# A change to a kernel

A Trainium2 kernel in raw Bass. Each change is traced through the code before it is run; then its result is given, and at the end why.

## The inputs

From the reference program:

~~~python
D_MODEL = 2048
BATCH = 1
SEQ = 256
DEPTH = 1
HEAD_DIM = 64
A_HEADS = 16
A_KV_HEADS = 4
A_WINDOW = 128
A_BLOCK = 128
B_HEADS = 8
B_BLOCK = 256
B_TOPK = 3
B_QCHUNK = 32
C_HEADS = 8
C_LATENT = 128
IDX_HEADS = 8
IDX_DIM = 32
C_TOPK_MAX = 256
C_QCHUNK = 128
REL_BUCKETS = 32
REL_MAX_DIST = 2048
N_ATTN_HEADS = A_HEADS + B_HEADS + C_HEADS
PEER_HEADS = 8
PEER_KEYS = 128
PEER_N = PEER_KEYS * PEER_KEYS
PEER_QDIM = 256
PEER_TOPK = 16
PEER_TCHUNK = 128
EPS = 1e-6
NEG = -1e30
IN_SPLITS = (A_HEADS * HEAD_DIM, A_KV_HEADS * HEAD_DIM, A_KV_HEADS * HEAD_DIM,
             B_HEADS * HEAD_DIM, B_HEADS * HEAD_DIM, B_HEADS * HEAD_DIM,
             C_HEADS * HEAD_DIM, C_LATENT, IDX_HEADS * IDX_DIM, IDX_DIM, IDX_HEADS,
             D_MODEL, D_MODEL, D_MODEL)
IN_COLS = sum(IN_SPLITS)
kernel_name = "hybrid_gated_swa_moba_dsa_peer"
_drawn_inputs = setup_inputs
def setup_inputs(seed: int = 0) -> dict:
    key = jax.random.key(seed)
    ks = jax.random.split(key, 18)
    def nrm(k, shape, scale):
        return jax.random.normal(k, shape, jnp.float32) * scale
    L = DEPTH
    return {
        "x": nrm(ks[0], (BATCH, SEQ, D_MODEL), 1.0),
        "rel_bias": nrm(ks[1], (REL_BUCKETS, N_ATTN_HEADS), 0.5),
        "g_mix": 1.0 + nrm(ks[2], (L, D_MODEL), 0.02),
        "w_in": nrm(ks[3], (L, D_MODEL, IN_COLS), D_MODEL ** -0.5),
        "a_sinks": nrm(ks[4], (L, A_HEADS), 0.5),
        "c_lat_gain": 1.0 + nrm(ks[5], (L, C_LATENT), 0.02),
        "c_w_uk": nrm(ks[6], (L, C_LATENT, C_HEADS, HEAD_DIM), C_LATENT ** -0.5),
        "c_w_uv": nrm(ks[7], (L, C_LATENT, C_HEADS, HEAD_DIM), C_LATENT ** -0.5),
        "w_br_a": nrm(ks[8], (L, A_HEADS * HEAD_DIM, D_MODEL), (A_HEADS * HEAD_DIM) ** -0.5),
        "w_br_b": nrm(ks[9], (L, B_HEADS * HEAD_DIM, D_MODEL), (B_HEADS * HEAD_DIM) ** -0.5),
        "w_br_c": nrm(ks[10], (L, C_HEADS * HEAD_DIM, D_MODEL), (C_HEADS * HEAD_DIM) ** -0.5),
        "w_out": nrm(ks[11], (L, D_MODEL, D_MODEL), D_MODEL ** -0.5),
        "g_ffn": 1.0 + nrm(ks[12], (L, D_MODEL), 0.02),
        "peer_w_q": nrm(ks[13], (L, D_MODEL, PEER_HEADS * PEER_QDIM), D_MODEL ** -0.5),
        "peer_sub_keys": nrm(ks[14], (L, PEER_HEADS, 2, PEER_KEYS, PEER_QDIM // 2), (PEER_QDIM // 2) ** -0.5),
        "peer_u": nrm(ks[15], (L, PEER_N, D_MODEL), D_MODEL ** -0.5),
        "peer_v": nrm(ks[16], (L, PEER_N, D_MODEL), 0.25),
        "g_final": 1.0 + nrm(ks[17], (D_MODEL,), 0.02),
    }
def setup_inputs(seed=0):
    import zlib
    import numpy as np
    out = dict(_drawn_inputs(seed))
    spreads = {}
    factors = {'a_sinks': 23.462, 'c_lat_gain': 5.347, 'g_ffn': 10.319, 'g_final': 7.969}
    for name, (base, spread) in spreads.items():
        noise = np.random.default_rng([zlib.crc32(name.encode()), seed]).standard_normal(out[name].shape)
        drawn = base * np.exp(spread * noise) if base else spread * noise
        out[name] = __import__('jax').numpy.asarray(drawn.astype(out[name].dtype))
    for name, factor in factors.items():
        out[name] = (out[name] * factor).astype(out[name].dtype)
    return out
~~~

## The kernel

This version passes the check below. Parts that the changes do not touch are left out, as marked.

~~~python
import math
from contextlib import ExitStack
import numpy as np
import concourse.bass as bass
from concourse import mybir
F32 = mybir.dt.float32
FR = mybir.dt.float32r
U32 = mybir.dt.uint32
ALU = mybir.AluOpType
ACT = mybir.ActivationFunctionType
AX = mybir.AxisListType
P = 128
T, D = 256, 2048
NT = T // P
NK = D // P
HD = 64
A_HEADS, A_KV, B_HEADS, C_HEADS = 16, 4, 8, 8
A_WINDOW = 128
LATENT, IDX_HEADS, IDX_DIM = 128, 8, 32
C_TOPK = min(256, T // 4)
BUCKETS, MAX_DIST = 32, 2048
PH, PKEYS, PTOP = 8, 128, 16
EPS = 1e-6
NEG = -1e30
SCALE = HD ** -0.5
IDX_SCALE = (IDX_DIM ** -0.5) * (IDX_HEADS ** -0.5)
TAKEN = -3.0e38
QA = 0
KA = QA + A_HEADS * HD
VA = KA + A_KV * HD
QB = VA + A_KV * HD
KB = QB + B_HEADS * HD
VB = KB + B_HEADS * HD
QC = VB + B_HEADS * HD
CL = QC + C_HEADS * HD
IQ = CL + LATENT
IK = IQ + IDX_HEADS * IDX_DIM
GA = IK + IDX_DIM + IDX_HEADS
GB = GA + D
GC = GB + D
NRAW, NHL = 4, 2
FIRST_COLS = [CL, IK, IQ, IQ + P, KA, KA + P, VA, VA + P] + [KB + P * j for j in range(4)] + [VB + P * j for j in range(4)]
N_FIRST = len(FIRST_COLS)
PAIRS = 16
TURNED = [0, 6, 7, 12, 13, 14, 15]
WIDE = 512
NWIDE = D // WIDE
N_BR = N_FIRST + 4 * PAIRS
N_OUT = N_BR + NK
N_WQ = N_OUT + NK
LOOPS = {"a": (0, 4, QA), "b": (4, 2, QB), "c": (6, 2, QC)}
KT_B, KT_C = 4, 8
V_B, V_C = A_KV * HD, A_KV * HD + B_HEADS * HD
V_COLS = V_C + C_HEADS * HD
LAG = 2
W_INC = 48
RING = 4
NU = NT * PH
def bucket_onehots():
    d = 255 - np.arange(384)
    exact = BUCKETS // 2
    far = np.maximum(d, exact).astype(np.float32)
    large = exact + (np.log(far / np.float32(exact)) / np.float32(math.log(MAX_DIST / exact)) * np.float32(BUCKETS - exact)).astype(np.int32)
    bucket = np.where(d < exact, np.maximum(d, 0), np.minimum(large, BUCKETS - 1))
    out = np.zeros((BUCKETS + 1, 2, 384), np.float32)
    for n, keep in enumerate([(d >= 0) & (d < A_WINDOW), d >= 0]):
        out[np.where(keep, bucket, BUCKETS), n, np.arange(384)] = 1.0
    return out
def build(nc, x, rel_bias, g_mix, w_in, a_sinks, c_lat_gain, c_w_uk, c_w_uv, w_br_a, w_br_b, w_br_c,
          w_out, g_ffn, peer_w_q, peer_sub_keys, peer_u, peer_v, g_final, out):
    ctx = ExitStack()
    K = 1024
    base = 16896
    def at(name, kib, shape, dt=F32):
        return nc.alloc_sbuf_tensor_at(name, shape, dt, offset=base + int(kib * K))
    def sem(name):
        return ctx.enter_context(nc.semaphore(name))
# ... lines 78 to 94 left out
    ident = at("ident", 204.5, [P, P])
    sinkb = at("sinkb", 205, [P, A_HEADS])
    stat = at("stat", 205.0625, [P, 7, 8])
# ... lines 98 to 123 left out
    x1 = at("x1", 96, [P, NT, D])
    gffn = at("gffn", 8, [P, D])
    subk = at("subk", 0, [P, 2 * PH, P])
    h2 = at("h2", 112, [P, NT, D])
    h2T = at("h2T", 128, [P, NK, T])
    sc = at("sc", 144, [P, NU * 2 * PKEYS])
    subkT = at("subkT", 192, [P, 2 * PH, P])
    u_ring = at("u_ring", 0, [P, RING, D])
    v_ring = at("v_ring", 32, [P, RING, D])
    junk = at("junk", 160, [P, D])
    gfin = at("gfin", 168, [P, D])
    diag = at("diag", 176, [P, RING, P])
    sc_w = at("sc_w", 178, [P, 2, PKEYS])
    sc_r = at("sc_r", 179, [P, 2, PKEYS])
    cand = at("cand", 180, [P, PTOP, PTOP])
    cand_r = at("cand_r", 181, [P, PTOP, PTOP])
    pick = at("pick", 182, [P, 2, PTOP, PTOP])
    idx_all = at("idx_all", 184, [P, NU * PTOP], U32)
    gw_all = at("gw_all", 185, [P, NU * PTOP])
    qp_st = at("qp_st", 186, [P, 2, T])
    iota16 = at("iota16", 188, [P, PTOP])
    tv = at("tv", 188.0625, [P, 2, PTOP])
    ti = at("ti", 188.1875, [P, 2, PTOP], U32)
    tif = at("tif", 188.3125, [P, 2, PTOP])
    ts = at("ts", 188.4375, [P, PTOP])
    tp = at("tp", 188.5, [P, PTOP], U32)
    thl = at("thl", 188.5625, [P, 2, PTOP], U32)
    thlf = at("thlf", 188.6875, [P, 2, PTOP])
    esel = at("esel", 188.8125, [P, 2, PTOP])
    eidx = at("eidx", 188.9375, [P, PTOP])
    texp = at("texp", 189, [P, PTOP])
    dots = at("dots", 189.0625, [P, 2, PTOP])
    gel = at("gel", 189.1875, [P, 2, PTOP])
    coef = at("coef", 189.3125, [P, 2, PTOP])
    stage_u = at("stage_u", 189.4375, [P, 2, PTOP], U32)
    stage_v = at("stage_v", 189.5625, [P, 2, PTOP], U32)
    iota_i = at("iota_i", 189.6875, [P, PTOP], mybir.dt.int32)
    tsum = at("tsum", 189.75, [P, 8])
    outst = at("outst", 64, [P, NT, D])
    ps = ctx.enter_context(nc.psum_tensor("ps", [P, 8, 512], F32))
    J, S_BANK, O_BANK, T_BANK, PT_BANK = 0, 2, 4, 5, 6
    bias_dram = nc.dram_tensor("bias_by_distance", (32, 384), F32, kind="Internal")
    onehot_dram = nc.inline_tensor(bucket_onehots(), name="bucket_onehots").ap()
    bias_d = bias_dram.ap()
    bias_full = nc.dram_tensor("bias_by_query", (32, P, T), F32, kind="Internal").ap()
    x_in = sem("x_in")
    const_in = sem("const_in")
    uk_in = sem("uk_in")
# ... lines 172 to 179 left out
    ssq_ok = sem("ssq_ok")
# ... lines 181 to 208 left out
    g_pass = sem("g_pass")
# ... lines 210 to 225 left out
    x1_ok = sem("x1_ok")
# ... lines 227 to 232 left out
    iota_ok = sem("iota_ok")
# ... lines 234 to 238 left out
    idx_ok = sem("idx_ok")
    st_ok = sem("st_ok")
    u_in = [sem(f"u_in{i}") for i in range(RING)]
    v_in = [sem(f"v_in{i}") for i in range(RING)]
    dot_ok = sem("dot_ok")
    arg_ok = sem("arg_ok")
    th_ok = sem("th_ok")
    dg_ok = sem("dg_ok")
    acc_ok = sem("acc_ok")
    fin_in = sem("fin_in")
    o_ok = sem("o_ok")
    out_in = sem("out_in")
    w_in_v = w_in[0].rearrange("(k p) c -> p k c", p=P)
# ... lines 252 to 257 left out
    u_tab, v_tab = peer_u[0], peer_v[0]
    def span(start, size):
        return slice(start, start + size) if isinstance(start, int) else bass.ds(start, size)
    def wait(eng, s, value):
        if not isinstance(value, int) or value > 0:
            eng.wait_ge(s, value)
    def gate_on(eng, s, value, passed):
        if isinstance(value, int):
            return wait(eng, s, value)
        eng.wait_ge(s, value)
        eng.sem_inc(passed, 1)
    def attention_bodies(eng, body):
        for kind, (first, bodies, _) in LOOPS.items():
# ... lines 271 to 276 left out
    def peeled(eng, count, body):
        body(0)
        with eng.Fori(1, count) as i:
            body(i)
# ... lines 281 to 286 left out
    def _(sp):
        for t in range(NT):
            sp.dma_start(xin[:, t, :], x_v[:, t, :]).then_inc(x_in, 16)
        for n, c in enumerate(FIRST_COLS):
            wait(sp, lo_done, n - NRAW + 1)
            sp.dma_start(raw[:, n % NRAW], w_in_v[:, :, c:c + P]).then_inc(raw_in[n % NRAW], W_INC)
        def body(kind, i, b):
            qcol = LOOPS[kind][2]
            cols = [2 * P * i + qcol, 2 * P * i + (qcol + P)]
            cols += [2 * P * b + (g + P * par) for par in range(2) for g in (GA, GB, GC)]
            for j, c in enumerate(cols):
                sp.wait_ge(lo_done, 8 * b + (N_FIRST + j - NRAW + 1))
                sp.dma_start(raw[:, j % NRAW], w_in_v[:, :, span(c, P)]).then_inc(raw_in[j % NRAW], W_INC)
        attention_bodies(sp, body)
        def branch(i):
            for j in range(NRAW):
                sp.wait_ge(lo_done, NRAW * i + (N_BR + j - NRAW + 1))
                for v, k0, k1 in br_v:
                    sp.dma_start(raw[:, j, k0:k1], v[:, :, span(P * NRAW * i + P * j, P)]).then_inc(raw_in[j], W_INC // 3)
        peeled(sp, NK // NRAW, branch)
        def project(i):
            for j in range(NRAW):
                sp.wait_ge(lo_done, NRAW * i + (N_OUT + j - NRAW + 1))
                sp.dma_start(raw_wide[:, j], w_out_v[:, NRAW * j:NRAW * (j + 1), span(WIDE * i, WIDE)]).then_inc(raw_in[j], W_INC)
        project(0)
        sp.wait_ge(m_mul, NK)
        sp.dma_start(x1[:, :, :], x_v).then_inc(x1_in, 16)
        sp.dma_start(gffn[:, :], g_ffn.to_broadcast([P, D])).then_inc(x1_in, 16)
        sp.dma_start(subk[:, :, :], peer_sub_keys[0].rearrange("h s k d -> k (h s) d")).then_inc(sk_in, 16)
        with sp.Fori(1, NK // NRAW) as i:
            project(i)
        for j in range(NRAW):
            sp.wait_ge(lo_done, N_WQ + j - NRAW + 1)
            sp.dma_start(raw[:, j], w_q_v[:, :, P * j:P * j + P]).then_inc(raw_in[j], W_INC)
        with sp.Fori(1, NK // NRAW) as i:
            for j in range(NRAW):
                sp.wait_ge(blk_done, NRAW * i + (N_WQ + j - NRAW + 1))
                sp.dma_start(raw[:, j], w_q_v[:, :, bass.ds(P * NRAW * i + P * j, P)]).then_inc(raw_in[j], W_INC)
        sp.wait_ge(x1_ok, NWIDE)
        sp.dma_start(gfin[:, :], g_final.rearrange("(a d) -> a d", a=1).to_broadcast([P, D])).then_inc(fin_in, 16)
        for t in range(NT):
            sp.wait_ge(o_ok, t + 1)
            sp.dma_start(out_v[:, t, :], outst[:, t, :]).then_inc(out_in, 16)
        sp.wait_ge(out_in, 16 * NT)
    @block.gpsimd
    def _(pool):
        nc.gpsimd.memset(ident[:, :], 0.0).then_inc(ident_ok, 1)
        pool.wait_ge(ident_ok, 1)
        nc.gpsimd.affine_select(out=ident[:, :], in_=ident[:, :], compare_op=ALU.not_equal, fill=1.0, base=0,
                                pattern=[[-1, P]], channel_multiplier=1).then_inc(ident_ok, 1)
        def load_bias(g):
            pool.dma_start(bias_st[:, g % 2], bias_full[2 * g:2 * g + 2].rearrange("h p s -> p h s")).then_inc(b_in[g % 2], 16)
# ... lines 339 to 346 left out
        src = bass.AP(bias_d.tensor, P - 1, [[3 * P, 32], [-1, P], [1, T]])
# ... lines 348 to 364 left out
        def merge(i):
            for j in range(NRAW):
                m = NRAW * i + j
                wait(pool, m_lo, m - NRAW + 1)
                pool.wait_ge(m_mul, m + 1)
                nc.gpsimd.tensor_tensor(mtmp[:, j % 2, 0], mtmp[:, j % 2, 0], mtmp[:, j % 2, 1], ALU.add).then_inc(m_sum, 1)
                pool.wait_ge(m_sum, 2 * m + 1)
                nc.gpsimd.tensor_tensor(msum[:, j], mtmp[:, j % 2, 0], mtmp[:, j % 2, 2], ALU.add).then_inc(m_sum, 1)
        peeled(pool, NK // NRAW, merge)
        pool.wait_ge(x1_ok, NWIDE)
        nc.gpsimd.iota(iota_i[:, :], pattern=[[1, PTOP]], base=0, channel_multiplier=0).then_inc(iota_ok, 1)
        def phase(c, par, u_on=True, v_on=True):
            staged = 0
            if isinstance(c, int):
                staged = min(c, NU - 1) + 1 + max(0, c - LAG + 1)
            else:
                staged = 2 * c + (2 - LAG)
            if u_on:
                pool.wait_ge(idx_ok, c + 1)
                nc.gpsimd.tensor_copy(stage_u[:, par], idx_all[:, span(PTOP * c, PTOP)]).then_inc(st_ok, 1)
            if v_on:
                nc.gpsimd.tensor_copy(stage_v[:, par], idx_all[:, span(PTOP * c - PTOP * LAG, PTOP)]).then_inc(st_ok, 1)
            pool.wait_ge(st_ok, staged)
            for k in range(PTOP):
                if u_on:
                    gate_on(pool, dot_ok, PTOP * c + (k - RING + 1), g_pass)
                    pool.indirect_dma_start(u_ring[:, k % RING], None, u_tab,
                                            bass.IndirectOffsetOnAxis(ap=stage_u[:, par, k:k + 1], axis=0)).then_inc(u_in[k % RING], 16)
                if v_on:
                    gate_on(pool, acc_ok, PTOP * c + (k - RING + 1 - PTOP * LAG), g_pass)
                    pool.indirect_dma_start(v_ring[:, k % RING], None, v_tab,
                                            bass.IndirectOffsetOnAxis(ap=stage_v[:, par, k:k + 1], axis=0)).then_inc(v_in[k % RING], 16)
        for c in range(LAG):
            phase(c, c % 2, v_on=False)
        for c in range(LAG, LAG + 2):
            phase(c, c % 2)
        with pool.Fori((LAG + 2) // 2, NU // 2) as i:
            for par in range(2):
                phase(2 * i + par, par)
        for c in range(NU, NU + LAG):
            phase(c, c % 2, u_on=False)
    @block.scalar
    def _(act):
        act.dma_start(gain_rows[0:NK, :], g_mix[0].rearrange("(k p) -> k p", p=P)).then_inc(const_in, 16)
        act.dma_start(gain_rows[NK:NK + 1, :], c_lat_gain).then_inc(const_in, 16)
        act.dma_start(onehot[:, :, :], onehot_dram).then_inc(const_in, 16)
        act.dma_start(relx[0:BUCKETS, :], rel_bias).then_inc(const_in, 16)
        act.dma_start(sinkb[:, :], a_sinks.to_broadcast([P, A_HEADS])).then_inc(const_in, 16)
        act.dma_start(w_uk[:, :], c_w_uk[0].rearrange("c h d -> c (h d)")).then_inc(uk_in, 16)
        act.dma_start(w_uv[:, :], c_w_uv[0].rearrange("c h d -> c (h d)")).then_inc(uk_in, 16)
# ... lines 415 to 418 left out
        def root(q, cols):
            act.wait_ge(ve_ok, q + 1)
            nc.scalar.activation(stat[:, q, 4:4 + cols], stat[:, q, 2:2 + cols], ACT.Sqrt).then_inc(rt_ok, 1)
# ... lines 422 to 531 left out
            def hi(j):
                high(n0, j)
# ... lines 534 to 589 left out
        def exps_of(u):
            act.wait_ge(top_ok, u + 1)
            nc.scalar.activation(texp[:, :], texp[:, :], ACT.Exp, accum_out=tsum[:, 0:1]).then_inc(ex_ok, 1)
        def tanh_of(u):
            act.wait_ge(arg_ok, u + 1)
            nc.scalar.activation(gel[:, 1], gel[:, 0], ACT.Tanh, scale=math.sqrt(2.0 / math.pi)).then_inc(th_ok, 1)
        sc_by_tile = sc[:, :].rearrange("p (t r) -> p t r", t=NT)
        for w in range(2 * PH):
            act.wait_ge(blk_done, N_WQ + w + 1)
            wait(act, s2_pe, w - 1)
            nc.scalar.activation(qp_st[:, w % 2], ps[:, J + w % 2, 0:T], ACT.Copy).then_inc(qp_ev, 1)
            act.wait_ge(s2_pe, w + 1)
            nc.scalar.activation(sc_by_tile[:, :, PKEYS * w:PKEYS * w + PKEYS], ps[:, S_BANK + w % 2, 0:2 * PKEYS].rearrange("p (t k) -> p t k", t=NT),
                                 ACT.Copy).then_inc(s2_ev, 1)
            if w in (1, 3, 5):
                exps_of(w // 2)
        tanh_of(0)
        with act.Fori(LAG, NU - 1) as c:
            exps_of(c + 1)
            tanh_of(c - 1)
        def out_norm(t):
            act.wait_ge(acc_ok, PTOP * PH * (t + 1))
            nc.scalar.activation(outst[:, t], ps[:, 4 * t:4 * t + 4, :], ACT.Square, accum_out=stat[:, 5 + t, 0:1]).then_inc(ssq_ok, 1)
            root(5 + t, 1)
        out_norm(0)
        tanh_of(NU - 2)
        tanh_of(NU - 1)
        out_norm(1)
    @block.vector
    def _(dve):
        def mean_root(q, cols, count):
            s = stat[:, q]
            dve.wait_ge(ssq_ok, q + 1)
            nc.vector.tensor_scalar(s[:, 2:2 + cols], s[:, 0:cols], 1.0 / count, EPS, ALU.mult, ALU.add).then_inc(ve_ok, 1)
            dve.wait_ge(rt_ok, q + 1)
            nc.vector.reciprocal(s[:, 6:6 + cols], s[:, 4:4 + cols])
            dve.drain()
            nc.vector.tensor_tensor(s[:, 4:4 + cols], s[:, 6:6 + cols], s[:, 6:6 + cols], ALU.mult)
            dve.drain()
            nc.vector.tensor_tensor(s[:, 4:4 + cols], s[:, 4:4 + cols], s[:, 2:2 + cols], ALU.mult)
            dve.drain()
            nc.vector.tensor_scalar(s[:, 4:4 + cols], s[:, 4:4 + cols], -0.5, 1.5, ALU.mult, ALU.add)
            dve.drain()
            nc.vector.tensor_tensor(s[:, 6:6 + cols], s[:, 6:6 + cols], s[:, 4:4 + cols], ALU.mult)
            dve.drain()
# ... lines 635 to 773 left out
        for c in range(NWIDE):
# ... lines 775 to 778 left out
            cols = x1[:, :, WIDE * c:WIDE * (c + 1)]
            nc.vector.tensor_tensor(cols, cols, ps[:, 2 * (c % 2):2 * (c % 2) + 2, :], ALU.add).then_inc(x1_ok, 1)
            if not last_one:
                low(NRAW * c + N_OUT, 5)
        for t in range(NT):
            mean_root(3 + t, 1, D)
            nc.vector.scalar_tensor_tensor(out=h2[:, t], in0=x1[:, t], scalar=stat[:, 3 + t, 6:7], in1=gffn[:, :],
                                           op0=ALU.mult, op1=ALU.mult).then_inc(h2_ok, 1)
        dve.wait_ge(iota_ok, 1)
        nc.vector.tensor_copy(iota16[:, :], iota_i[:, :])
        def pick_experts(u):
            nc.vector.tensor_copy(sc_w[:, :, :], sc[:, span(2 * PKEYS * u, 2 * PKEYS)].rearrange("p (s k) -> p s k", s=2))
            dve.drain()
            for s in range(2):
                nc.vector.max(tv[:, s, 0:8], sc_w[:, s])
            dve.drain()
            for s in range(2):
                nc.vector.max_index(ti[:, s, 0:8], tv[:, s, 0:8], sc_w[:, s])
                nc.vector.match_replace(sc_r[:, s], tv[:, s, 0:8], sc_w[:, s], TAKEN)
            dve.drain()
            for s in range(2):
                nc.vector.max(tv[:, s, 8:16], sc_r[:, s])
            dve.drain()
            for s in range(2):
                nc.vector.max_index(ti[:, s, 8:16], tv[:, s, 8:16], sc_r[:, s])
            nc.vector.tensor_tensor(cand[:, :, :], tv[:, 0].unsqueeze(2).to_broadcast([P, PTOP, PTOP]),
                                    tv[:, 1].unsqueeze(1).to_broadcast([P, PTOP, PTOP]), ALU.add)
            dve.drain()
            flat, flat_r = cand[:, :, :].rearrange("p a b -> p (a b)"), cand_r[:, :, :].rearrange("p a b -> p (a b)")
            nc.vector.max(ts[:, 0:8], flat)
            nc.vector.tensor_copy(tif[:, :, :], ti[:, :, :])
            dve.drain()
            nc.vector.max_index(tp[:, 0:8], ts[:, 0:8], flat)
            nc.vector.match_replace(flat_r, ts[:, 0:8], flat, TAKEN)
            dve.drain()
            nc.vector.max(ts[:, 8:16], flat_r)
            dve.drain()
            nc.vector.max_index(tp[:, 8:16], ts[:, 8:16], flat_r)
            nc.vector.tensor_scalar(texp[:, :], ts[:, :], ts[:, 0:1], None, ALU.subtract).then_inc(top_ok, 1)
            dve.drain()
            nc.vector.tensor_scalar(thl[:, 0], tp[:, :], 4, None, ALU.logical_shift_right)
            nc.vector.tensor_scalar(thl[:, 1], tp[:, :], PTOP - 1, None, ALU.bitwise_and)
            dve.drain()
            nc.vector.tensor_copy(thlf[:, :, :], thl[:, :, :])
            dve.drain()
            for s in range(2):
                nc.vector.tensor_tensor(pick[:, s], thlf[:, s].unsqueeze(2).to_broadcast([P, PTOP, PTOP]),
                                        iota16[:, :].unsqueeze(1).to_broadcast([P, PTOP, PTOP]), ALU.is_equal)
            dve.drain()
            for s in range(2):
                nc.vector.tensor_tensor(pick[:, s], pick[:, s], tif[:, s].unsqueeze(1).to_broadcast([P, PTOP, PTOP]), ALU.mult)
            dve.drain()
            nc.vector.tensor_reduce(esel[:, :, :], pick[:, :, :, :], AX.X, ALU.add)
            dve.drain()
            nc.vector.scalar_tensor_tensor(out=eidx[:, :], in0=esel[:, 0], scalar=float(PKEYS), in1=esel[:, 1], op0=ALU.mult, op1=ALU.add)
            dve.drain()
            nc.vector.tensor_copy(idx_all[:, span(PTOP * u, PTOP)], eidx[:, :]).then_inc(idx_ok, 1)
            dve.wait_ge(ex_ok, u + 1)
            nc.vector.reciprocal(tsum[:, 1:2], tsum[:, 0:1])
            dve.drain()
            nc.vector.tensor_scalar(gw_all[:, span(PTOP * u, PTOP)], texp[:, :], tsum[:, 1:2], 0.5, ALU.mult, ALU.mult)
        def dot(u, par, tile, k):
            dve.wait_ge(u_in[k % RING], 16 * (PTOP // RING) * u + 16 * (k // RING + 1))
            nc.vector.tensor_tensor_reduce(out=u_ring[:, k % RING], in0=u_ring[:, k % RING], in1=h2[:, tile], scale=1.0, scalar=0.0,
                                           op0=ALU.mult, op1=ALU.add, accum_out=dots[:, par, k:k + 1]).then_inc(dot_ok, 1)
        def diagonal(u, par, k):
            wait(dve, acc_ok, PTOP * u + (k - RING + 1))
            nc.vector.tensor_scalar(diag[:, k % RING], ident[:, :], coef[:, par, k:k + 1], None, ALU.mult).then_inc(dg_ok, 1)
        def coefficients(u, par):
            d = dots[:, par]
            dve.drain()
            nc.vector.tensor_tensor(gel[:, 0], d, d, ALU.mult)
            dve.drain()
            nc.vector.tensor_scalar(gel[:, 0], gel[:, 0], 0.044715, 1.0, ALU.mult, ALU.add)
            dve.drain()
            nc.vector.tensor_tensor(gel[:, 0], gel[:, 0], d, ALU.mult).then_inc(arg_ok, 1)
            dve.wait_ge(th_ok, u + 1)
            nc.vector.scalar_tensor_tensor(out=coef[:, par], in0=gel[:, 1], scalar=1.0, in1=d, op0=ALU.add, op1=ALU.mult)
            dve.drain()
            nc.vector.tensor_tensor(coef[:, par], coef[:, par], gw_all[:, span(PTOP * u, PTOP)], ALU.mult)
            dve.drain()
        def phase(c, par, tile, top=True, dots_on=True, weights=True):
            if top:
                pick_experts(c + 1)
            for k in range(PTOP):
                if dots_on:
                    dot(c, par, tile, k)
                if not isinstance(c, int) or c >= LAG:
                    diagonal(c - LAG, par, k)
            if weights:
                coefficients(c - 1, 1 - par)
        def out_norm(t):
            dve.wait_ge(fin_in, 16)
            mean_root(5 + t, 1, D)
            nc.vector.scalar_tensor_tensor(out=outst[:, t], in0=ps[:, 4 * t:4 * t + 4, :].rearrange("p a b -> p (a b)"),
                                           scalar=stat[:, 5 + t, 6:7], in1=gfin[:, :], op0=ALU.mult, op1=ALU.mult).then_inc(o_ok, 1)
        dve.wait_ge(s2_ev, 2)
        dve.drain()
        pick_experts(0)
        dve.wait_ge(s2_ev, 4)
        phase(0, 0, 0, weights=False)
        dve.wait_ge(s2_ev, 6)
        phase(1, 1, 0)
        dve.wait_ge(s2_ev, 8)
        phase(2, 0, 0)
        dve.wait_ge(s2_ev, 2 * PH)
        phase(3, 1, 0)
        with dve.Fori(2, PH // 2) as i:
            for par in range(2):
                phase(2 * i + par, par, 0)
        with dve.Fori(PH // 2, NU // 2 - 1) as i:
            for par in range(2):
                phase(2 * i + par, par, 1)
        phase(NU - 2, 0, 1)
        out_norm(0)
        phase(NU - 1, 1, 1, top=False)
        phase(NU, 0, 1, top=False, dots_on=False)
        phase(NU + 1, 1, 1, top=False, dots_on=False, weights=False)
        out_norm(1)
    @block.tensor
    def _(pe):
        PRODUCTS = ((0, 0), (0, 1), (1, 0))
        w_parts, act_parts, mg_parts = (w_hi, w_lo), (act_hi, act_lo), (mg_hi, mg_lo)
        w_wide = [w[:, :, :, :].rearrange("p s (a b) c -> p s a (b c)", b=WIDE // P) for w in w_parts]
        def by_column(out_ap, slot, k0, k1, waits=None):
            for k in range(k0, k1):
                if waits is not None:
                    waits(k)
                for m, (wp, ap) in enumerate(PRODUCTS):
# ... lines 908 to 1070 left out
        def queries(i):
            for j in range(NRAW):
# ... lines 1073 to 1078 left out
                pe.wait_ge(qp_ev, w + 1)
                wait(pe, s2_ev, NRAW * i + (j - 1))
                for t in range(NT):
                    last = nc.tensor.matmul(ps[:, S_BANK + j % 2, P * t:P * t + P], qp_st[:, j % 2, P * t:P * t + P],
                                            subkT[:, span(w, 1)], start=True, stop=True)
                last.then_inc(s2_pe, 1)
        peeled(pe, NK // NRAW, queries)
        pe.wait_ge(s2_ev, 2 * PH)
        def add_rows(u, t, last_u=False):
            for k in range(PTOP):
                pe.wait_ge(v_in[k % RING], 16 * (PTOP // RING) * u + 16 * (k // RING + 1))
                pe.wait_ge(dg_ok, PTOP * u + (k + 1))
                for c in range(4):
                    last = nc.tensor.matmul(ps[:, 4 * t + c, :], diag[:, k % RING], v_ring[:, k % RING, 512 * c:512 * c + 512],
                                            start=False, stop=(last_u and k == PTOP - 1))
                last.then_inc(acc_ok, 1)
        for t in range(NT):
            for c in range(4):
                nc.tensor.matmul(ps[:, 4 * t + c, :], ident[:, :], x1[:, t, 512 * c:512 * c + 512], start=True, stop=False)
            with pe.Fori(PH // 2 * t, PH // 2 * (t + 1) - 1) as i:
                for par in range(2):
                    add_rows(2 * i + par, t)
            add_rows(PH * (t + 1) - 2, t)
            add_rows(PH * (t + 1) - 1, t, last_u=True)
_INS = ["x", "rel_bias", "g_mix", "w_in", "a_sinks", "c_lat_gain", "c_w_uk", "c_w_uv", "w_br_a", "w_br_b", "w_br_c",
        "w_out", "g_ffn", "peer_w_q", "peer_sub_keys", "peer_u", "peer_v", "g_final"]
def kernel(**inputs):
# ... lines 1106 to 1111 left out
    for name in _INS:
        a = _np.ascontiguousarray(inputs[name])
        arrays[f"in_{name}"] = a
        args.append(nc.dram_tensor(f"in_{name}", a.shape, _mybir.dt.from_np(a.dtype), kind="ExternalInput").ap())
    args.append(nc.dram_tensor("out_0", (1, T, D), F32, kind="ExternalOutput").ap())
# ... lines 1117 to 1120 left out
~~~

## The check

Each version is built for the chip and then run in the instruction-level simulator with its race detector on. The run must end, and the outputs must be finite and agree with the reference within bounds. A version can fail by a data race, a semaphore race, a deadlock, NaN or inf, wrong values, a read of memory that it has not written, or a refusal by the build. The simulator fills memory that was never written with NaN and refuses most reads of bytes that still belong to an earlier tile. The race detector takes semaphore waits and drains, with what follows from them, as order. Queue order serves between TensorE's matmuls and transposes, except in the row-tile case below; on another engine it does not order a compute instruction's write after an earlier compute instruction's read, whatever the distance. It also counts as data races, when nothing orders them, two engines on one PSUM bank and 32-partition quadrant, reads included; two matmuls from different row tiles of one tiling mode into one bank and quadrant; and two Pool instructions in which different Q7 cores both read or both write the same 16 partitions, the cores being counted from each operand's start partition. A wait on an engine's compute instruction covers its earlier compute instructions. Most reads of SBUF or PSUM bytes last written under another tensor's name are refused, padding included.

## Change 1, to the kernel above

~~~diff
--- before.py
+++ after.py
@@ -52,7 +52,9 @@
 KT_B, KT_C = 4, 8
 V_B, V_C = A_KV * HD, A_KV * HD + B_HEADS * HD
 V_COLS = V_C + C_HEADS * HD
-LAG = 2
+PICKS = PH * PTOP
+GTOK = 4
+GROUPS = P // GTOK
 W_INC = 48
 RING = 4
 NU = NT * PH
@@ -124,47 +126,55 @@
     x1 = at("x1", 96, [P, NT, D])
     gffn = at("gffn", 8, [P, D])
     subk = at("subk", 0, [P, 2 * PH, P])
-    h2 = at("h2", 112, [P, NT, D])
-    h2T = at("h2T", 128, [P, NK, T])
+    ct = at("ct", 0, [P, PKEYS, T])
+    h2T = at("h2T", 16, [P, NK, T])
+    qp_st = at("qp_st", 32, [P, 2, T])
+    subkT = at("subkT", 112, [P, 2 * PH, P])
+    junk = at("junk", 120, [P, D])
+    h2 = at("h2", 128, [P, NT, D])
     sc = at("sc", 144, [P, NU * 2 * PKEYS])
-    subkT = at("subkT", 192, [P, 2 * PH, P])
-    u_ring = at("u_ring", 0, [P, RING, D])
-    v_ring = at("v_ring", 32, [P, RING, D])
-    junk = at("junk", 160, [P, D])
-    gfin = at("gfin", 168, [P, D])
-    diag = at("diag", 176, [P, RING, P])
-    sc_w = at("sc_w", 178, [P, 2, PKEYS])
-    sc_r = at("sc_r", 179, [P, 2, PKEYS])
-    cand = at("cand", 180, [P, PTOP, PTOP])
-    cand_r = at("cand_r", 181, [P, PTOP, PTOP])
-    pick = at("pick", 182, [P, 2, PTOP, PTOP])
-    idx_all = at("idx_all", 184, [P, NU * PTOP], U32)
-    gw_all = at("gw_all", 185, [P, NU * PTOP])
-    qp_st = at("qp_st", 186, [P, 2, T])
-    iota16 = at("iota16", 188, [P, PTOP])
-    tv = at("tv", 188.0625, [P, 2, PTOP])
-    ti = at("ti", 188.1875, [P, 2, PTOP], U32)
-    tif = at("tif", 188.3125, [P, 2, PTOP])
-    ts = at("ts", 188.4375, [P, PTOP])
-    tp = at("tp", 188.5, [P, PTOP], U32)
-    thl = at("thl", 188.5625, [P, 2, PTOP], U32)
-    thlf = at("thlf", 188.6875, [P, 2, PTOP])
-    esel = at("esel", 188.8125, [P, 2, PTOP])
-    eidx = at("eidx", 188.9375, [P, PTOP])
-    texp = at("texp", 189, [P, PTOP])
-    dots = at("dots", 189.0625, [P, 2, PTOP])
-    gel = at("gel", 189.1875, [P, 2, PTOP])
-    coef = at("coef", 189.3125, [P, 2, PTOP])
-    stage_u = at("stage_u", 189.4375, [P, 2, PTOP], U32)
-    stage_v = at("stage_v", 189.5625, [P, 2, PTOP], U32)
-    iota_i = at("iota_i", 189.6875, [P, PTOP], mybir.dt.int32)
-    tsum = at("tsum", 189.75, [P, 8])
-    outst = at("outst", 64, [P, NT, D])
+    u_ring = at("u_ring", 160, [P, RING, D])
+    sc_w = at("sc_w", 192, [P, 2, PKEYS])
+    sc_r = at("sc_r", 193, [P, 2, PKEYS])
+    cand = at("cand", 194, [P, PTOP, PTOP])
+    iota_i = at("iota_i", 194, [P, P], mybir.dt.int32)
+    cand_r = at("cand_r", 195, [P, PTOP, PTOP])
+    pick = at("pick", 196, [P, 2, PTOP, PTOP])
+    idx_all = at("idx_all", 198, [P, NU * PTOP], U32)
+    cw_all = at("cw_all", 199, [P, NU * PTOP])
+    key_all = at("key_all", 200, [P, 2, NU * PTOP])
+    tv = at("tv", 202.0625, [P, 2, PTOP])
+    ti = at("ti", 202.1875, [P, 2, PTOP], U32)
+    tif = at("tif", 202.3125, [P, 2, PTOP])
+    ts = at("ts", 202.4375, [P, PTOP])
+    tp = at("tp", 202.5, [P, PTOP], U32)
+    thl = at("thl", 202.5625, [P, 2, PTOP], U32)
+    thlf = at("thlf", 202.6875, [P, 2, PTOP])
+    esel = at("esel", 202.8125, [P, 2, PTOP])
+    eidx = at("eidx", 202.9375, [P, PTOP])
+    texp = at("texp", 203, [P, PTOP])
+    dots = at("dots", 203.0625, [P, 2, PTOP])
+    gel = at("gel", 203.1875, [P, 2, PTOP])
+    coef = at("coef", 203.3125, [P, 2, PTOP])
+    stage_u = at("stage_u", 203.4375, [P, 2, PTOP], U32)
+    tsum = at("tsum", 203.75, [P, 8])
+    pickT = at("pickT", 205.46875, [P, 3, P])
+    iota_f = at("iota_f", 206.96875, [P, P])
+    one1 = at("one1", 144, [P, 2, GTOK, PKEYS])
+    one2 = at("one2", 148, [P, 2, GTOK, PKEYS])
+    v_hi = at("v_hi", 128, [P, NHL, D], FR)
+    v_lo = at("v_lo", 144, [P, NHL, D], FR)
+    c_hi = at("c_hi", 192, [P, NHL, T], FR)
+    c_lo = at("c_lo", 194, [P, NHL, T], FR)
+    gfin = at("gfin", 196, [P, D])
+    x1f = at("x1f", 0, [P, NT, D])
+    outst = at("outst", 16, [P, NT, D])
     ps = ctx.enter_context(nc.psum_tensor("ps", [P, 8, 512], F32))
     J, S_BANK, O_BANK, T_BANK, PT_BANK = 0, 2, 4, 5, 6
     bias_dram = nc.dram_tensor("bias_by_distance", (32, 384), F32, kind="Internal")
     onehot_dram = nc.inline_tensor(bucket_onehots(), name="bucket_onehots").ap()
     bias_d = bias_dram.ap()
+    x1_d = nc.dram_tensor("x1_kept", (P, NT, D), F32, kind="Internal").ap()
     bias_full = nc.dram_tensor("bias_by_query", (32, P, T), F32, kind="Internal").ap()
     x_in = sem("x_in")
     const_in = sem("const_in")
@@ -239,12 +249,23 @@
     idx_ok = sem("idx_ok")
     st_ok = sem("st_ok")
     u_in = [sem(f"u_in{i}") for i in range(RING)]
-    v_in = [sem(f"v_in{i}") for i in range(RING)]
     dot_ok = sem("dot_ok")
     arg_ok = sem("arg_ok")
     th_ok = sem("th_ok")
-    dg_ok = sem("dg_ok")
+    cw_ok = sem("cw_ok")
+    x1_out = sem("x1_out")
+    pk_pe = sem("pk_pe")
+    pk_ev = sem("pk_ev")
+    oh_ok = sem("oh_ok")
+    c_pe = sem("c_pe")
+    c_ev = sem("c_ev")
+    v_in = [sem(f"v_in{i}") for i in range(RING)]
+    vh_ok = sem("vh_ok")
+    vl_ok = sem("vl_ok")
     acc_ok = sem("acc_ok")
+    fin_pe = sem("fin_pe")
+    res_in = sem("res_in")
+    sum_ok = sem("sum_ok")
     fin_in = sem("fin_in")
     o_ok = sem("o_ok")
     out_in = sem("out_in")
@@ -318,12 +339,29 @@
         for j in range(NRAW):
             sp.wait_ge(lo_done, N_WQ + j - NRAW + 1)
             sp.dma_start(raw[:, j], w_q_v[:, :, P * j:P * j + P]).then_inc(raw_in[j], W_INC)
+        sp.wait_ge(x1_ok, NWIDE)
+        sp.dma_start(x1_d, x1[:, :, :]).then_inc(x1_out, 16)
         with sp.Fori(1, NK // NRAW) as i:
             for j in range(NRAW):
                 sp.wait_ge(blk_done, NRAW * i + (N_WQ + j - NRAW + 1))
                 sp.dma_start(raw[:, j], w_q_v[:, :, bass.ds(P * NRAW * i + P * j, P)]).then_inc(raw_in[j], W_INC)
-        sp.wait_ge(x1_ok, NWIDE)
+        v_blocks = v_tab.rearrange("(b p) d -> b p d", p=P)
+        def load_v(n, slot):
+            sp.dma_start(u_ring[:, slot], v_blocks[n] if isinstance(n, int) else v_blocks[bass.ds(n, 1)].rearrange("b p d -> (b p) d")).then_inc(v_in[slot], 16)
+        for j in range(RING):
+            sp.wait_ge(dot_ok, NU * PTOP - RING + 1 + j)
+            load_v(j, j)
+        def stream(i0, i1):
+            with sp.Fori(i0, i1) as i:
+                for j in range(RING):
+                    sp.wait_ge(vl_ok, RING * i + (j - RING + 1))
+                    load_v(RING * i + j, j)
+        half = PKEYS // RING // 2
+        stream(1, half)
+        sp.wait_ge(vl_ok, RING * (half - 1))
         sp.dma_start(gfin[:, :], g_final.rearrange("(a d) -> a d", a=1).to_broadcast([P, D])).then_inc(fin_in, 16)
+        sp.dma_start(x1f[:, :, :], x1_d).then_inc(res_in, 16)
+        stream(half, PKEYS // RING)
         for t in range(NT):
             sp.wait_ge(o_ok, t + 1)
             sp.dma_start(out_v[:, t, :], outst[:, t, :]).then_inc(out_in, 16)
@@ -372,37 +410,20 @@
                 nc.gpsimd.tensor_tensor(msum[:, j], mtmp[:, j % 2, 0], mtmp[:, j % 2, 2], ALU.add).then_inc(m_sum, 1)
         peeled(pool, NK // NRAW, merge)
         pool.wait_ge(x1_ok, NWIDE)
-        nc.gpsimd.iota(iota_i[:, :], pattern=[[1, PTOP]], base=0, channel_multiplier=0).then_inc(iota_ok, 1)
-        def phase(c, par, u_on=True, v_on=True):
-            staged = 0
-            if isinstance(c, int):
-                staged = min(c, NU - 1) + 1 + max(0, c - LAG + 1)
-            else:
-                staged = 2 * c + (2 - LAG)
-            if u_on:
-                pool.wait_ge(idx_ok, c + 1)
-                nc.gpsimd.tensor_copy(stage_u[:, par], idx_all[:, span(PTOP * c, PTOP)]).then_inc(st_ok, 1)
-            if v_on:
-                nc.gpsimd.tensor_copy(stage_v[:, par], idx_all[:, span(PTOP * c - PTOP * LAG, PTOP)]).then_inc(st_ok, 1)
-            pool.wait_ge(st_ok, staged)
+        nc.gpsimd.iota(iota_i[:, :], pattern=[[1, P]], base=0, channel_multiplier=0).then_inc(iota_ok, 1)
+        def phase(c, par):
+            pool.wait_ge(idx_ok, c + 1)
+            nc.gpsimd.tensor_copy(stage_u[:, par], idx_all[:, span(PTOP * c, PTOP)]).then_inc(st_ok, 1)
+            pool.wait_ge(st_ok, c + 1)
             for k in range(PTOP):
-                if u_on:
-                    gate_on(pool, dot_ok, PTOP * c + (k - RING + 1), g_pass)
-                    pool.indirect_dma_start(u_ring[:, k % RING], None, u_tab,
-                                            bass.IndirectOffsetOnAxis(ap=stage_u[:, par, k:k + 1], axis=0)).then_inc(u_in[k % RING], 16)
-                if v_on:
-                    gate_on(pool, acc_ok, PTOP * c + (k - RING + 1 - PTOP * LAG), g_pass)
-                    pool.indirect_dma_start(v_ring[:, k % RING], None, v_tab,
-                                            bass.IndirectOffsetOnAxis(ap=stage_v[:, par, k:k + 1], axis=0)).then_inc(v_in[k % RING], 16)
-        for c in range(LAG):
-            phase(c, c % 2, v_on=False)
-        for c in range(LAG, LAG + 2):
-            phase(c, c % 2)
-        with pool.Fori((LAG + 2) // 2, NU // 2) as i:
+                gate_on(pool, dot_ok, PTOP * c + (k - RING + 1), g_pass)
+                pool.indirect_dma_start(u_ring[:, k % RING], None, u_tab,
+                                        bass.IndirectOffsetOnAxis(ap=stage_u[:, par, k:k + 1], axis=0)).then_inc(u_in[k % RING], 16)
+        phase(0, 0)
+        phase(1, 1)
+        with pool.Fori(1, NU // 2) as i:
             for par in range(2):
                 phase(2 * i + par, par)
-        for c in range(NU, NU + LAG):
-            phase(c, c % 2, u_on=False)
     @block.scalar
     def _(act):
         act.dma_start(gain_rows[0:NK, :], g_mix[0].rearrange("(k p) -> k p", p=P)).then_inc(const_in, 16)
@@ -601,20 +622,52 @@
             act.wait_ge(s2_pe, w + 1)
             nc.scalar.activation(sc_by_tile[:, :, PKEYS * w:PKEYS * w + PKEYS], ps[:, S_BANK + w % 2, 0:2 * PKEYS].rearrange("p (t k) -> p t k", t=NT),
                                  ACT.Copy).then_inc(s2_ev, 1)
-            if w in (1, 3, 5):
+            if w in (1, 3):
                 exps_of(w // 2)
-        tanh_of(0)
-        with act.Fori(LAG, NU - 1) as c:
-            exps_of(c + 1)
+            if w == 8:
+                tanh_of(0)
+                exps_of(2)
+        def picks_turned(tile):
+            act.wait_ge(pk_pe, tile + 1)
+            nc.scalar.activation(pickT[:, :, :], ps[:, 5, 0:3 * P].rearrange("p (a t) -> p a t", a=3), ACT.Copy).then_inc(pk_ev, 1)
+        def matrices(G, par, tok):
+            act.wait_ge(c_pe, G + 1)
+            nc.scalar.activation(ct[:, :, span(tok, GTOK)], ps[:, 6 + par].rearrange("p (t i) -> p i t", t=GTOK), ACT.Copy).then_inc(c_ev, 1)
+        with act.Fori(3, PH) as c:
+            tanh_of(c - 2)
+            exps_of(c)
+        tanh_of(PH - 2)
+        exps_of(PH)
+        act.wait_ge(x1_out, 16)
+        def phase(c):
             tanh_of(c - 1)
-        def out_norm(t):
-            act.wait_ge(acc_ok, PTOP * PH * (t + 1))
-            nc.scalar.activation(outst[:, t], ps[:, 4 * t:4 * t + 4, :], ACT.Square, accum_out=stat[:, 5 + t, 0:1]).then_inc(ssq_ok, 1)
+            if not isinstance(c, int) or c < NU - 1:
+                exps_of(c + 1)
+            if isinstance(c, int) and c == PH:
+                picks_turned(0)
+            for q in range(4):
+                matrices(GTOK * c + (q - GTOK * PH), q % 2, PTOP * c + (GTOK * q - PTOP * PH))
+        phase(PH)
+        with act.Fori(PH + 1, NU - 1) as c:
+            phase(c)
+        phase(NU - 1)
+        tanh_of(NU - 1)
+        picks_turned(1)
+        with act.Fori(0, GROUPS // 2) as i:
+            for par in range(2):
+                matrices(2 * i + (GROUPS + par), par, 2 * GTOK * i + (GTOK * par + P))
+        act.wait_ge(c_ev, NT * GROUPS)
+        def high_v(i):
+            for j in range(RING):
+                act.wait_ge(v_in[j], 16 * i + 16)
+                wait(act, acc_ok, RING * i + (j - NHL + 1))
+                nc.scalar.activation(v_hi[:, j % NHL], u_ring[:, j], ACT.Copy)
+                nc.scalar.activation(c_hi[:, j % NHL], ct[:, span(RING * i + j, 1)], ACT.Copy).then_inc(vh_ok, 1)
+        peeled(act, PKEYS // RING, high_v)
+        for t in range(NT):
+            act.wait_ge(sum_ok, t + 1)
+            nc.scalar.activation(outst[:, t], x1f[:, t], ACT.Square, accum_out=stat[:, 5 + t, 0:1]).then_inc(ssq_ok, 1)
             root(5 + t, 1)
-        out_norm(0)
-        tanh_of(NU - 2)
-        tanh_of(NU - 1)
-        out_norm(1)
     @block.vector
     def _(dve):
         def mean_root(q, cols, count):
@@ -785,7 +838,7 @@
             nc.vector.scalar_tensor_tensor(out=h2[:, t], in0=x1[:, t], scalar=stat[:, 3 + t, 6:7], in1=gffn[:, :],
                                            op0=ALU.mult, op1=ALU.mult).then_inc(h2_ok, 1)
         dve.wait_ge(iota_ok, 1)
-        nc.vector.tensor_copy(iota16[:, :], iota_i[:, :])
+        nc.vector.tensor_copy(iota_f[:, :], iota_i[:, :])
         def pick_experts(u):
             nc.vector.tensor_copy(sc_w[:, :, :], sc[:, span(2 * PKEYS * u, 2 * PKEYS)].rearrange("p (s k) -> p s k", s=2))
             dve.drain()
@@ -823,60 +876,68 @@
             dve.drain()
             for s in range(2):
                 nc.vector.tensor_tensor(pick[:, s], thlf[:, s].unsqueeze(2).to_broadcast([P, PTOP, PTOP]),
-                                        iota16[:, :].unsqueeze(1).to_broadcast([P, PTOP, PTOP]), ALU.is_equal)
+                                        iota_f[:, 0:PTOP].unsqueeze(1).to_broadcast([P, PTOP, PTOP]), ALU.is_equal)
             dve.drain()
             for s in range(2):
                 nc.vector.tensor_tensor(pick[:, s], pick[:, s], tif[:, s].unsqueeze(1).to_broadcast([P, PTOP, PTOP]), ALU.mult)
             dve.drain()
             nc.vector.tensor_reduce(esel[:, :, :], pick[:, :, :, :], AX.X, ALU.add)
             dve.drain()
+            nc.vector.tensor_copy(key_all[:, :, span(PTOP * u, PTOP)], esel[:, :, :])
             nc.vector.scalar_tensor_tensor(out=eidx[:, :], in0=esel[:, 0], scalar=float(PKEYS), in1=esel[:, 1], op0=ALU.mult, op1=ALU.add)
             dve.drain()
             nc.vector.tensor_copy(idx_all[:, span(PTOP * u, PTOP)], eidx[:, :]).then_inc(idx_ok, 1)
             dve.wait_ge(ex_ok, u + 1)
             nc.vector.reciprocal(tsum[:, 1:2], tsum[:, 0:1])
             dve.drain()
-            nc.vector.tensor_scalar(gw_all[:, span(PTOP * u, PTOP)], texp[:, :], tsum[:, 1:2], 0.5, ALU.mult, ALU.mult)
+            nc.vector.tensor_scalar(cw_all[:, span(PTOP * u, PTOP)], texp[:, :], tsum[:, 1:2], 0.5, ALU.mult, ALU.mult)
         def dot(u, par, tile, k):
             dve.wait_ge(u_in[k % RING], 16 * (PTOP // RING) * u + 16 * (k // RING + 1))
             nc.vector.tensor_tensor_reduce(out=u_ring[:, k % RING], in0=u_ring[:, k % RING], in1=h2[:, tile], scale=1.0, scalar=0.0,
                                            op0=ALU.mult, op1=ALU.add, accum_out=dots[:, par, k:k + 1]).then_inc(dot_ok, 1)
-        def diagonal(u, par, k):
-            wait(dve, acc_ok, PTOP * u + (k - RING + 1))
-            nc.vector.tensor_scalar(diag[:, k % RING], ident[:, :], coef[:, par, k:k + 1], None, ALU.mult).then_inc(dg_ok, 1)
+        def gelu_argument(u, par):
+            d = dots[:, par]
+            dve.drain()
+            nc.vector.tensor_tensor(gel[:, 0], d, d, ALU.mult)
+            dve.drain()
+            nc.vector.tensor_scalar(gel[:, 0], gel[:, 0], 0.044715, 1.0, ALU.mult, ALU.add)
+            dve.drain()
+            nc.vector.tensor_tensor(gel[:, 0], gel[:, 0], d, ALU.mult).then_inc(arg_ok, 1)
         def coefficients(u, par):
-            d = dots[:, par]
-            dve.drain()
-            nc.vector.tensor_tensor(gel[:, 0], d, d, ALU.mult)
-            dve.drain()
-            nc.vector.tensor_scalar(gel[:, 0], gel[:, 0], 0.044715, 1.0, ALU.mult, ALU.add)
-            dve.drain()
-            nc.vector.tensor_tensor(gel[:, 0], gel[:, 0], d, ALU.mult).then_inc(arg_ok, 1)
             dve.wait_ge(th_ok, u + 1)
-            nc.vector.scalar_tensor_tensor(out=coef[:, par], in0=gel[:, 1], scalar=1.0, in1=d, op0=ALU.add, op1=ALU.mult)
-            dve.drain()
-            nc.vector.tensor_tensor(coef[:, par], coef[:, par], gw_all[:, span(PTOP * u, PTOP)], ALU.mult)
-            dve.drain()
-        def phase(c, par, tile, top=True, dots_on=True, weights=True):
-            if top:
-                pick_experts(c + 1)
+            nc.vector.scalar_tensor_tensor(out=coef[:, par], in0=gel[:, 1], scalar=1.0, in1=dots[:, par], op0=ALU.add, op1=ALU.mult)
+            dve.drain()
+            w = cw_all[:, span(PTOP * u, PTOP)]
+            nc.vector.tensor_tensor(w, coef[:, par], w, ALU.mult).then_inc(cw_ok, 1)
+        def one_hot(G, par, tok, m):
+            if m == 0:
+                wait(dve, c_pe, G - 1)
+                nc.vector.tensor_tensor(one2[:, par], iota_f[:, :].unsqueeze(1).to_broadcast([P, GTOK, P]),
+                                        pickT[:, 1, span(tok, GTOK)].unsqueeze(2).to_broadcast([P, GTOK, P]), ALU.is_equal)
+            last = nc.vector.tensor_scalar(one1[:, par, m], iota_f[:, :], pickT[:, 0, span(tok, 1)], pickT[:, 2, span(tok, 1)],
+                                           ALU.is_equal, ALU.mult)
+            if m == GTOK - 1:
+                last.then_inc(oh_ok, 1)
+        def phase(c, par, tile, top=True):
+            first = isinstance(c, int) and c == 0
             for k in range(PTOP):
-                if dots_on:
-                    dot(c, par, tile, k)
-                if not isinstance(c, int) or c >= LAG:
-                    diagonal(c - LAG, par, k)
-            if weights:
-                coefficients(c - 1, 1 - par)
-        def out_norm(t):
-            dve.wait_ge(fin_in, 16)
-            mean_root(5 + t, 1, D)
-            nc.vector.scalar_tensor_tensor(out=outst[:, t], in0=ps[:, 4 * t:4 * t + 4, :].rearrange("p a b -> p (a b)"),
-                                           scalar=stat[:, 5 + t, 6:7], in1=gfin[:, :], op0=ALU.mult, op1=ALU.mult).then_inc(o_ok, 1)
+                if k == 0 and not first:
+                    gelu_argument(c - 1, 1 - par)
+                dot(c, par, tile, k)
+                if k == 0 and not first:
+                    coefficients(c - 1, 1 - par)
+                if k == 0 and top:
+                    pick_experts(c + 1)
+                if k == 0 and isinstance(c, int) and c == PH:
+                    dve.wait_ge(pk_ev, 1)
+                if tile == 1:
+                    q = k // GTOK
+                    one_hot(GTOK * c + (q - GTOK * PH), q % 2, PTOP * c + (k - PTOP * PH), k % GTOK)
         dve.wait_ge(s2_ev, 2)
         dve.drain()
         pick_experts(0)
         dve.wait_ge(s2_ev, 4)
-        phase(0, 0, 0, weights=False)
+        phase(0, 0, 0)
         dve.wait_ge(s2_ev, 6)
         phase(1, 1, 0)
         dve.wait_ge(s2_ev, 8)
@@ -886,15 +947,34 @@
         with dve.Fori(2, PH // 2) as i:
             for par in range(2):
                 phase(2 * i + par, par, 0)
-        with dve.Fori(PH // 2, NU // 2 - 1) as i:
+        for c in (PH, PH + 1):
+            phase(c, c % 2, 1)
+        with dve.Fori(PH // 2 + 1, PH - 1) as i:
             for par in range(2):
                 phase(2 * i + par, par, 1)
         phase(NU - 2, 0, 1)
-        out_norm(0)
         phase(NU - 1, 1, 1, top=False)
-        phase(NU, 0, 1, top=False, dots_on=False)
-        phase(NU + 1, 1, 1, top=False, dots_on=False, weights=False)
-        out_norm(1)
+        gelu_argument(NU - 1, 1)
+        coefficients(NU - 1, 1)
+        dve.wait_ge(pk_ev, 2)
+        with dve.Fori(0, GROUPS // 2) as i:
+            for par in range(2):
+                for m in range(GTOK):
+                    one_hot(2 * i + (GROUPS + par), par, 2 * GTOK * i + (GTOK * par + m), m)
+        with dve.Fori(0, PKEYS // RING) as i:
+            for j in range(RING):
+                dve.wait_ge(vh_ok, RING * i + (j + 1))
+                nc.vector.tensor_tensor(c_lo[:, j % NHL], ct[:, span(RING * i + j, 1)].rearrange("p a t -> p (a t)"),
+                                        c_hi[:, j % NHL].bitcast(F32), ALU.subtract)
+                nc.vector.tensor_tensor(v_lo[:, j % NHL], u_ring[:, j], v_hi[:, j % NHL].bitcast(F32), ALU.subtract).then_inc(vl_ok, 1)
+        dve.wait_ge(res_in, 16)
+        dve.wait_ge(fin_in, 16)
+        for t in range(NT):
+            dve.wait_ge(fin_pe, t + 1)
+            nc.vector.tensor_tensor(x1f[:, t], x1f[:, t], ps[:, 4 * t:4 * t + 4, :].rearrange("p a b -> p (a b)"), ALU.add).then_inc(sum_ok, 1)
+            mean_root(5 + t, 1, D)
+            nc.vector.scalar_tensor_tensor(out=outst[:, t], in0=x1f[:, t], scalar=stat[:, 5 + t, 6:7], in1=gfin[:, :],
+                                           op0=ALU.mult, op1=ALU.mult).then_inc(o_ok, 1)
     @block.tensor
     def _(pe):
         PRODUCTS = ((0, 0), (0, 1), (1, 0))
@@ -1084,22 +1164,47 @@
                 last.then_inc(s2_pe, 1)
         peeled(pe, NK // NRAW, queries)
         pe.wait_ge(s2_ev, 2 * PH)
-        def add_rows(u, t, last_u=False):
-            for k in range(PTOP):
-                pe.wait_ge(v_in[k % RING], 16 * (PTOP // RING) * u + 16 * (k // RING + 1))
-                pe.wait_ge(dg_ok, PTOP * u + (k + 1))
-                for c in range(4):
-                    last = nc.tensor.matmul(ps[:, 4 * t + c, :], diag[:, k % RING], v_ring[:, k % RING, 512 * c:512 * c + 512],
-                                            start=False, stop=(last_u and k == PTOP - 1))
-                last.then_inc(acc_ok, 1)
-        for t in range(NT):
-            for c in range(4):
-                nc.tensor.matmul(ps[:, 4 * t + c, :], ident[:, :], x1[:, t, 512 * c:512 * c + 512], start=True, stop=False)
-            with pe.Fori(PH // 2 * t, PH // 2 * (t + 1) - 1) as i:
-                for par in range(2):
-                    add_rows(2 * i + par, t)
-            add_rows(PH * (t + 1) - 2, t)
-            add_rows(PH * (t + 1) - 1, t, last_u=True)
+        def turn_picks(tile):
+            pe.wait_ge(cw_ok, PH * (tile + 1))
+            cols = slice(PICKS * tile, PICKS * (tile + 1))
+            for m, src in enumerate((key_all[:, 0, cols], key_all[:, 1, cols], cw_all[:, cols])):
+                last = nc.tensor.transpose(ps[:, 5, P * m:P * m + P], src, ident[:, :])
+            last.then_inc(pk_pe, 1)
+        def matrices(G, par):
+            pe.wait_ge(oh_ok, G + 1)
+            wait(pe, c_ev, G - 1)
+            for m in range(GTOK):
+                last = nc.tensor.matmul(ps[:, 6 + par, PKEYS * m:PKEYS * m + PKEYS], one2[:, par, m], one1[:, par, m], start=True, stop=True)
+            last.then_inc(c_pe, 1)
+        turn_picks(0)
+        for par in range(2):
+            matrices(par, par)
+        with pe.Fori(1, GROUPS // 2) as i:
+            for par in range(2):
+                matrices(2 * i + par, par)
+        turn_picks(1)
+        with pe.Fori(GROUPS // 2, GROUPS) as i:
+            for par in range(2):
+                matrices(2 * i + par, par)
+        pe.wait_ge(c_ev, NT * GROUPS)
+        v_parts, c_parts = (v_hi, v_lo), (c_hi, c_lo)
+        def add_block(i, first=False, final=False):
+            for j in range(RING):
+                pe.wait_ge(vl_ok, RING * i + (j + 1))
+                for t in range(NT):
+                    for c in range(4):
+                        for m, (vp, cp) in enumerate(PRODUCTS):
+                            last = nc.tensor.matmul(ps[:, 4 * t + c, :], c_parts[cp][:, j % NHL, P * t:P * t + P],
+                                                    v_parts[vp][:, j % NHL, WIDE * c:WIDE * c + WIDE],
+                                                    start=(first and j == 0 and m == 0), stop=(final and j == RING - 1 and m == 2))
+                    if final and j == RING - 1:
+                        last.then_inc(fin_pe, 1)
+                if not (final and j == RING - 1):
+                    last.then_inc(acc_ok, 1)
+        add_block(0, first=True)
+        with pe.Fori(1, PKEYS // RING - 1) as i:
+            add_block(i)
+        add_block(PKEYS // RING - 1, final=True)
 _INS = ["x", "rel_bias", "g_mix", "w_in", "a_sinks", "c_lat_gain", "c_w_uk", "c_w_uv", "w_br_a", "w_br_b", "w_br_c",
         "w_out", "g_ffn", "peer_w_q", "peer_sub_keys", "peer_u", "peer_v", "g_final"]
 def kernel(**inputs):
~~~

### Trace

1. The diff, in order.
 - Constants: LAG goes; PICKS=128, GTOK=4 and GROUPS=32 arrive.
 - SBUF map: ct 0–128 KiB, h2T 16, qp_st 32, subkT 112, junk 120, h2 128, u_ring 160, scratch 192–204, pickT and iota_f above stat. Late overlays are one1/one2 and v_lo (144), v_hi (128), c_hi/c_lo (192), gfin (196), x1f (0) and outst (16). x1_d is new in DRAM.
 - Semaphores: cw_ok, pk_*, oh_ok, c_*, vh_ok, vl_ok, fin_pe, res_in, sum_ok and x1_out.
 - SP: stores x1, streams peer_v in 128 blocks through u_ring, reloads x1.
 - Pool: gathers only u.
 - ACT: reordered exps/tanh, pick copies, ct copies, high_v, final norm.
 - DVE: split GELU, one_hot, c_lo/v_lo, final sum.
 - PE: pick transposes, one-hot matmuls, block matmuls.

2. Space. iota_f ends at 206.96875+0.5 = 207.46875 KiB, or 212448 bytes; plus 16896 gives 229344 against 229376. It fits. Other tenants above 205.28 sit in the left-out lines 98–123 and cannot be judged.

3. Is the algebra right? After the transpose, pickT has 128 picks on partitions and tokens on the free axis. The matmul `one2.T @ one1` gives [second key, first key]. ACT writes `"p (t i) -> p i t"` into ct[:, i, token]. Expert = 128*first+second, and v block b holds rows 128b+p, so ct row b multiplies v block b with the contraction over the second key. Repeated experts sum in the matmul. The weight is 0.5·softmax·(1+tanh)·d, as before.

4. Can the ACT/DVE reordering deadlock? ACT runs exps 0 at w=1, exps 1 at w=3, then tanh 0 and exps 2 at w=8. DVE phase 0 picks 1; phase 1 argues 0, dots, waits th_ok 1, then picks 2, matching ACT. No w step after 8 is needed before those. Phases 2–7 need tanh c-1 then exps c+1; the ACT loop gives (1,3)…(5,7), then 6 and 8. Phase 8 needs tanh 7 and exps 9, then waits pk_ev 1. `turn_picks(0)` waits cw_ok 8, incremented by coefficients(7) at k=0 of phase 8, before that wait. Phase 9's tanh 8 sits behind ACT groups 0–3, whose one-hots finish in phase 8. At the end cw_ok 16 comes before picks_turned(1) on every queue. No cycle.

5. One-hot slots. Group G writes slot G%2 after c_pe≥G-1, so G-2 has been multiplied. PE writes bank 6+par after c_ev≥G-1, so G-2 has been copied out. For G=0 and 1 both waits vanish; G=2 waits for 1; G=63 waits for 62. Bank 5's second transposes wait cw_ok 16, which follows th_ok 16, issued by ACT after its first bank-5 read. The same cw_ok follows every tile-0 DVE read of pickT. Several start=True matmuls in one bank clear only bits, as the Trainium skill's PSUM page states, and none of them accumulates.

6. Does one1/one2 (144–152) destroy live scores? That region holds sc units 0–7. Phase 7 picks unit 8, at 152; one_hot starts in phase 8, and pick_experts drains after its sc read. Closed.

7. Does ct destroy live bytes? x1 at 96 is saved, and ACT waits x1_out before phase 8. qp_st, h2T and subkT are read by PE before `turn_picks`, so c_pe covers them. raw's exact address is left out, but its PE reads precede too. h2 lies outside ct. iota_i shares cand: DVE's iota_f copy is followed by `dve.drain()` before cand is written.

8. Gathers. Pool phase c reuses stage_u[par] after phase c-1 waited dot_ok 16(c-1)+12, so all c-2 gathers have landed and been consumed. st_ok c+1 matches one copy per phase.

9. The v ring. Slot j's last dot is number 253+j, exactly the SP wait. Later, block 4i+j waits vl_ok 4i+j-3, which is block 4(i-1)+j+1. ACT's v_hi read is covered since DVE waited vh_ok first. v_in reaches 16(i+1) before ACT's wait, and the next load follows that wait, so one slot has one load in flight.

10. v_hi over h2: block 0 may land while dots 254–256 still read h2. Does ACT then overwrite? Before high_v, ACT needs the copies of all 64 groups, whose tile-1 one-hots follow every dot. v_lo over one1/one2 follows vh_ok, which follows those copies.

11. Two-slot parts. Block n on ACT waits acc_ok n-1, so block n-2 is fully multiplied, and DVE's reads of c_hi/v_hi for it are done. Block 127 waits 126; the total is 127, since the final block increments fin_pe instead. Block 0 has start=True for each of eight banks at m=0 only. Before it PE waits c_ev 64, so ACT no longer reads banks 6 and 7.

12. x1f lands on ct rows 0–15 and gfin on 196–204. SP waits vl_ok 60, so rows 0–59 are consumed and cw_all, key_all and stage_u are dead. The x1_d store is ordered through ACT's x1_out wait, then vh_ok and vl_ok. outst covers rows 16–31, written after sum_ok.

13. Final norm. fin_pe 1 releases banks 0–3 while PE works on 4–7. ACT squares x1f into outst, then root; DVE overwrites outst after rt_ok, and drains inside mean_root cover the x1f read. Counts 6 and 7 for q=5 and 6 match.

14. Operands. `nc.scalar.activation(c_hi..., ct[:, span(...,1)])` has [P,1,T] into [P,T]. The earlier out_norm passed [P,4,512] into [P,2048], so equal counts are accepted there. one_hot's two [P,1] scalars are both fp32, so of the same dtype, as the Trainium skill's VectorE page requires. Their register offset has no direct precedent in the printed code; no printed line shows it refused.

15. Could moved subkT (112) or junk (120) meet an earlier tenant? Who writes subkT, and when, is left out. h2 formerly occupied those bytes, but only after x1_ok. This remains the main uncertainty.

16. Weighing: no printed line yields a fault. The riskiest new access is v_hi over h2, closed by `act.wait_ge(c_ev, NT * GROUPS)` and the c_pe waits before it. The forecast is a pass, with doubt left for the unseen subkT timing and the dynamic pointer scalars.

Verdict before the run: it passes the check (chance of passing: 73 in 100).

### Result

The version passed the check.

## Why change 1 passed

A near version deadlocked:

~~~text
DeadlockException: Deadlock detected!
simulate(): machine quiescent with 8 timeline(s) still parked — deadlock:
  Core 0: ACT waits for DVE, DVE waits for ACT.
  The program has branches, so an instruction said to be still to come may never run.
  Core 0: ACT is stuck at I-2189 (Activation, kernel.py:613): top_ok (Sem172) is 2 and must be >= 3. DVE I-3534 (TensorScalarPtr, kernel.py:868) would add 1, but comes 29 instructions after I-3505, where DVE is stuck; 9 more instructions would add to it.
[cut]
~~~

From that version to this one:

~~~diff
--- before.py
+++ after.py
@@ -623,6 +623,9 @@
             nc.scalar.activation(sc_by_tile[:, :, PKEYS * w:PKEYS * w + PKEYS], ps[:, S_BANK + w % 2, 0:2 * PKEYS].rearrange("p (t k) -> p t k", t=NT),
                                  ACT.Copy).then_inc(s2_ev, 1)
-            if w in (1, 3, 5):
+            if w in (1, 3):
                 exps_of(w // 2)
+            if w == 8:
+                tanh_of(0)
+                exps_of(2)
         def picks_turned(tile):
             act.wait_ge(pk_pe, tile + 1)
@@ -631,5 +634,4 @@
             act.wait_ge(c_pe, G + 1)
             nc.scalar.activation(ct[:, :, span(tok, GTOK)], ps[:, 6 + par].rearrange("p (t i) -> p i t", t=GTOK), ACT.Copy).then_inc(c_ev, 1)
-        tanh_of(0)
         with act.Fori(3, PH) as c:
             tanh_of(c - 2)
~~~

The riskiest place is the handshake around unit 2. The change moves `pick_experts(c + 1)` in DVE's `phase` behind `coefficients(c - 1, 1 - par)`, which opens with `dve.wait_ge(th_ok, u + 1)`. In phase 1 DVE therefore needs `tanh_of(0)` before `pick_experts(2)` can raise top_ok to 3.

The near version ran `exps_of(2)` at w=5 and `tanh_of(0)` only after the w loop. ACT stopped at top_ok 2, needing 3. DVE was stuck at I-3505, 29 instructions before the increment; the part of the message shown does not name its wait, but says that DVE waits for ACT, and by the code `th_ok` in `coefficients(0, 0)` is the only wait on ACT there still unmet (`s2_ev` 6 and `ex_ok` 2 are already reached). Each engine waited for the other.

This version prevents it with `if w == 8: tanh_of(0)` followed by `exps_of(2)`. `tanh_of(0)` needs arg_ok 1, given by `gelu_argument` early in phase 1. That phase opens on `dve.wait_ge(s2_ev, 6)`, already met after w=5, and pick 1 needs only `exps_of(1)` at w=3.

Before change 1, phase 1 ran `pick_experts(2)` first and the GELU last, so the late `tanh_of(0)` was harmless.

The rule, from the code and the message: ACT's blocking waits must follow the order in which DVE can satisfy them.

The trace in hindsight. The forecast was right. Step 4 decided it: it orders `tanh_of(0)` before `exps_of(2)` at w=8 and sees that phase 1 needs them in that order. Step 9's "block 4(i-1)+j+1" is the vl_ok count; counted from zero, the block that frees the slot is 4(i-1)+j. Recounted: slot j's last dot 253+j, vl_ok 60 and the 127 acc_ok increments stand. Step 15 and part of step 2 rest on left-out lines; step 14 left the register-offset pointer scalars open. The pass settles these doubts for the build and simulator, not for the chip (not run).

To carry over. When a change reorders blocking steps on one engine, list the partner engine's waits in program order and check that each is satisfied by work that does not sit behind a later one, above all in unrolled first trips.
